# A change to a kernel

A Trainium2 kernel in Tile. Each change is traced through the code before it is run; then its result is given, and at the end why.

## The inputs

From the reference program:

~~~python
D_MODEL = 1024
BATCH = 1
SEQ = 1024
DEPTH = 1
EPS = 1e-6
A_HEAD_DIM = 64
A_HEADS_PER_GROUP = 4
A_GROUPS = ((128, 1), (512, 4), (2048, 16))
A_HEADS = A_HEADS_PER_GROUP * len(A_GROUPS)
A_WIDTH = A_HEADS * A_HEAD_DIM
A_OUT = A_HEADS_PER_GROUP * A_HEAD_DIM
A_ROT_DIM = A_HEAD_DIM // 4
A_ROPE_THETA = 500000.0
B_HEADS = 8
B_NOPE = 64
B_ROPE = 32
B_QK = B_NOPE + B_ROPE
B_V = 64
B_Q_RANK = 512
B_KV_RANK = 256
B_ROPE_THETA = 10000.0
B_BLOCK = 128
B_OUT = B_HEADS * B_V
D_FF = 4 * D_MODEL
IN_A = 3 * A_WIDTH
IN_B = B_Q_RANK + B_KV_RANK + B_ROPE
IN_G = 2 * D_MODEL
IN_TOTAL = IN_A + IN_B + IN_G
kernel_name = "hybrid_dilated_swa_mla_block"
_drawn_inputs = setup_inputs
def setup_inputs(seed: int = 0) -> dict:
    key = jax.random.key(seed)
    ks = jax.random.split(key, 18)
    f = jnp.float32
    def w(k, shape):
        return jax.random.normal(k, shape, f) * (shape[0] ** -0.5)
    def gain(k, n):
        return 1.0 + 0.05 * jax.random.normal(k, (n,), f)
    return {
        "x": jax.random.normal(ks[0], (BATCH, SEQ, D_MODEL), f),
        "norm_mix_pre": gain(ks[1], D_MODEL),
        "w_in": w(ks[2], (D_MODEL, IN_TOTAL)),
        "b_gate": 0.02 * jax.random.normal(ks[3], (IN_G,), f),
        "mla_q_norm": gain(ks[4], B_Q_RANK),
        "mla_w_uq": w(ks[5], (B_Q_RANK, B_HEADS * B_QK)),
        "mla_kv_norm": gain(ks[6], B_KV_RANK),
        "mla_w_ukv": w(ks[7], (B_KV_RANK, B_HEADS * (B_NOPE + B_V))),
        "w_o_a": w(ks[8], (A_OUT, D_MODEL)),
        "w_o_b": w(ks[9], (B_OUT, D_MODEL)),
        "w_out": w(ks[10], (D_MODEL, D_MODEL)),
        "norm_mix_post": gain(ks[11], D_MODEL),
        "norm_mlp_pre": gain(ks[12], D_MODEL),
        "w_ff1": w(ks[13], (D_MODEL, D_FF)),
        "w_ff2": w(ks[14], (D_FF, D_MODEL)),
        "norm_mlp_post": gain(ks[15], D_MODEL),
    }
def setup_inputs(seed=0):
    import zlib
    import numpy as np
    out = dict(_drawn_inputs(seed))
    spreads = {}
    factors = {'b_gate': 8.0}
    for name, (base, spread) in spreads.items():
        noise = np.random.default_rng([zlib.crc32(name.encode()), seed]).standard_normal(out[name].shape)
        drawn = base * np.exp(spread * noise) if base else spread * noise
        out[name] = __import__('jax').numpy.asarray(drawn.astype(out[name].dtype))
    for name, factor in factors.items():
        out[name] = (out[name] * factor).astype(out[name].dtype)
    return out
~~~

## The kernel

This version passes the check below. Parts that the changes do not touch are left out, as marked.

~~~python
from contextlib import ExitStack
import numpy as np
import concourse.bass as bass
import concourse.tile as tile
from concourse import mybir
from concourse.masks import make_identity
from concourse._compat import with_exitstack
F32 = mybir.dt.float32
F32R = mybir.dt.float32r
AF = mybir.ActivationFunctionType
ALU = mybir.AluOpType
AX = mybir.AxisListType
P = 128
S = 1024
D = 1024
KT = D // P
TT = S // P
EPS = 1e-6
BIG = 3.0e38
NEG = -1.0e30
HA = 64
NJ = 4
NQK = 384
QR, KVR, ROPE = 512, 256, 32
BH, BQK, BV = 8, 96, 64
A_SCALE = HA ** -0.5
B_SCALE = BQK ** -0.5
DFF = 4096
def f32(ap):
    return ap.bitcast(F32)
class Filler:
    def __init__(self, gen):
        self.gen, self.credit = gen, 0.0
    def run(self, ns):
        self.credit += ns
        while self.credit > 0 and self.gen is not None:
            try:
                self.credit -= next(self.gen)
            except StopIteration:
                self.gen = None
    def unit(self):
        while self.gen is not None:
            try:
                if next(self.gen) == 0:
                    break
            except StopIteration:
                self.gen = None
        self.credit = 0.0
@with_exitstack
def tile_hybrid_block(ctx: ExitStack, tc: tile.TileContext, a: dict):
    nc = tc.nc
    V, C, G, PE, SP = nc.vector, nc.scalar, nc.gpsimd, nc.tensor, nc.sync
    def pool(stack, name, side="left", **kw):
        return stack.enter_context(tc.tile_pool(name=name, bufs=1, side=side, reuse_waits="tile", **kw))
    def psum_pool(stack, name):
        return stack.enter_context(tc.tile_pool(name=name, bufs=1, space=bass.MemoryType.PSUM, reuse_waits="tile"))
    ctx.enter_context(tc.manual_schedule())
    const = pool(ctx, "const")
    dram = ctx.enter_context(tc.tile_pool(name="dram", bufs=1, space=bass.MemoryType.DRAM))
    zg = [dram.tile([P, S], F32, name=f"zg{i}") for i in range(2 * KT)]
    hd = [dram.tile([P, D], F32, name=f"hd{i}") for i in range(TT)]
    ud = [dram.tile([P, S], F32, name=f"ud{i}") for i in range(DFF // P)]
    st_ps = ExitStack()
    ps = [psum_pool(st_ps, "psA")]
    def wide(name, tag="w", bufs=1):
        return ps[0].tile([P, 1024], F32, tag=tag, name=name, bufs=bufs)
    nbank = [3]
    def bank(name, tag="n", bufs=None):
        return ps[0].tile([P, 512], F32, tag=tag, name=name, bufs=bufs or nbank[0])
    def split(hi, lo, src, sub=None):
        C.copy(hi, src)
        (sub or V).tensor_sub(lo, src, f32(hi))
    def mm3(out, lhs, rhs, first, last):
        (lh, ll), (rh, rl) = lhs, rhs
        PE.matmul(out, lh, rh, start=first, stop=False)
        PE.matmul(out, lh, rl, start=False, stop=False)
        PE.matmul(out, ll, rh, start=False, stop=last)
    gpre = const.tile([P, KT], F32, name="gpre")
    SP.dma_start(gpre, a["g_pre"])
    ident = const.tile([P, P], F32, name="ident")
    make_identity(nc, ident)
    mhalf = const.tile([P, TT], F32, name="mhalf")
    G.memset(mhalf, -0.5)
    bgate = const.tile([P, 2 * KT], F32, name="bgate")
    r = const.tile([P, TT], F32, name="r")
    rr = const.tile([P, TT], F32, name="rr")
    r1 = const.tile([P, TT], F32, name="r1")
    r2 = const.tile([P, TT], F32, name="r2")
    def rsqrt(out, v):
        G.tensor_tensor(out, v, mhalf[:, :v.shape[1]], op=ALU.pow)
    st_oA, st_oB = ExitStack(), ExitStack()
    oA_pool = pool(st_oA, "oA", "right")
    oA = oA_pool.tile([P, 2, S], F32, name="oA")
    rbc = oA_pool.tile([P, S], F32, name="rbc")
    st_xT = ExitStack()
    xT_pool = pool(st_xT, "xT", "right")
    xh = [xT_pool.tile([P, S], F32R, name=f"xh{k}") for k in range(KT)]
    xl = [xT_pool.tile([P, S], F32R, name=f"xl{k}") for k in range(KT)]
    st_w = ExitStack()
    pw = pool(st_w, "pw")
    def fetch(src, rp=pw, bufs=3):
        raw = rp.tile([P, 1024], F32, tag="raw", name="raw", bufs=bufs)
        m = src.shape[-1]
        SP.dma_start(raw[:, :m], src)
        return raw[:, :m]
    def parts(raw, tag="W", size=768, bufs=8, sub=G):
        m = raw.shape[-1]
        hi = pw.tile([P, size], F32R, tag=tag, name=f"{tag}h", bufs=bufs)
        lo = pw.tile([P, size], F32R, tag=tag, name=f"{tag}l", bufs=bufs)
        split(hi[:, :m], lo[:, :m], raw, sub)
        return hi, lo
    def parts_g(raw, sub=G):
        return parts(raw, "wg", 1024, 4, sub)
    class Weight:
        def __init__(self, src, step):
            n = src.shape[-1]
            self.step, self.per = step, (768 // step) * step
            self.src = [src[:, c:min(c + self.per, n)] for c in range(0, n, self.per)]
            self.raw, self.chunks = [], []
        def fetch(self, n=1, **kw):
            for _ in range(n):
                if len(self.raw) < len(self.src):
                    self.raw.append(fetch(self.src[len(self.raw)], **kw))
        def split(self, n=1, sub=G):
            for _ in range(n):
                if len(self.chunks) < len(self.src):
                    if len(self.raw) == len(self.chunks):
                        self.fetch()
                    self.chunks.append(parts(self.raw[len(self.chunks)], sub=sub))
        def __call__(self, i, w=None, o=0):
            c, j = divmod(i * self.step, self.per)
            return tuple(t[:, j + o:j + o + (w or self.step)] for t in self.chunks[c])
    st0 = ExitStack()
    p0 = pool(st0, "p0")
    ss = const.tile([P, TT], F32, name="ss")
# ... lines 136 to 142 left out
    xrow = [fetch(a["x"][t * P:(t + 1) * P, :], p0, 20) for t in range(TT)]
    SP.dma_start(bgate, a["b_gate"])
    for k in range(KT):
        if k % 2 == 0:
            w0.split()
        C.activation(xh[k], xraw[k], AF.Copy, scale=gpre[:, k:k + 1])
# ... lines 149 to 160 left out
        C.activation(xrow[t], xrow[t], AF.Square, accum_out=ss[:, s1])
# ... lines 162 to 167 left out
    ca = pa.tile([P, TT, 16], F32, name="ca")
    sa = pa.tile([P, TT, 16], F32, name="sa")
    madd = pa.tile([P, 256], F32, name="madd")
    m01 = pa.tile([P, 512], F32, name="m01")
    padd = pa.tile([P, P], F32, name="padd")
    p01 = pa.tile([P, P], F32, name="p01")
    SP.dma_start(ca, a["cos_a"])
    SP.dma_start(sa, a["sin_a"])
    SP.dma_start(madd, a["band_add"])
    SP.dma_start(m01, a["band_01"])
    SP.dma_start(padd, a["par_add"])
    SP.dma_start(p01, a["par_01"])
    def tokens(ap, g, b):
        if g == 0:
            return ap[:, b * P:(b + 1) * P]
        d = 4 if g == 1 else 8
        v = ap.rearrange("p (i d) -> p d i", d=d)
        if g == 1:
            return v[:, b // 2, (b % 2) * P:(b % 2 + 1) * P]
        return v[:, b, :]
    QT = pa.tile([HA + 1, 3, S], F32, name="QT")
    KTt = pa.tile([HA + 1, 3, S], F32, name="KTt")
    def rope_a(t, pp):
        tk = pa.tile([P, NQK], F32, tag="tok", name="tok", bufs=3)
        C.activation(tk, pp[:, :NQK], AF.Copy, scale=r[:, t:t + 1])
        v = tk.rearrange("p (h d) -> p h d", d=HA)
        t1 = pa.tile([P, 6, 16], F32, tag="rt", name="rt1", bufs=2)
        t2 = pa.tile([P, 6, 16], F32, tag="rt2", name="rt2", bufs=2)
        bc = lambda x: x.unsqueeze(1).to_broadcast([P, 6, x.shape[-1]])
        V.tensor_mul(t1, v[:, :, 0:16], bc(ca[:, t, :]))
        V.tensor_mul(t2[:, :, 0:8], v[:, :, 8:16], bc(sa[:, t, 0:8]))
        V.tensor_mul(t2[:, :, 8:16], v[:, :, 0:8], bc(sa[:, t, 8:16]))
        V.tensor_add(v[:, :, 0:16], t1, t2)
        return tk
    def turn_a(t, tk):
        tok = slice(t * P, (t + 1) * P)
        pt = bank("ps_qkT")
        for i in range(3):
            PE.transpose(pt[:, i * P:(i + 1) * P], tk[:, i * P:(i + 1) * P], ident)
        pv = pt[:, :3 * P].rearrange("p (h t) -> p h t", h=3)
        C.copy(QT[0:HA, :, tok], pv[0:HA])
        V.tensor_copy(KTt[0:HA, :, tok], pv[HA:P])
    chores = []
# ... lines 211 to 225 left out
    def proj_v(g, w, after=None):
        for b in range(TT):
            if b % 2 == 0:
                vtile = pa.tile([P, 2, 384], F32, tag="v", name=f"v_{g}_{b}", bufs=12)
# ... lines 230 to 241 left out
    def gate_steps():
# ... lines 243 to 246 left out
        for n in range(2 * KT):
# ... lines 248 to 253 left out
            for hf in range(2):
# ... lines 255 to 266 left out
                z = zp[0].tile([P, 512], F32, tag="pA", name="z", bufs=zp[1])
                V.tensor_mul(z, pp, rbc[:, tok])
                SP.dma_start(zg[n][:, tok], z)
                yield 651 if hf == 0 else 0
    gates = Filler(gate_steps())
    mg = pa.tile([P, 3, TT], F32, name="mg")
    def band(b, n):
        return (64 if b == 0 else 0), (192 if b == n - 1 else 256)
    def other(ap, g, b):
        n = TT if g == 0 else 2
        bb = b if g == 0 else b % 2
        lo, hi = band(bb, n)
        t0 = bb * P - 64 + lo
        if g == 0:
            return ap[:, t0:t0 + hi - lo]
        return ap.rearrange("p (i d) -> p d i", d=4)[:, b // 2, t0:t0 + hi - lo]
    def rounded(g):
        qh = pa.tile([HA, S], F32R, tag="qh", name="qh", bufs=1)
        kh = pa.tile([HA, S], F32R, tag="kh", name="kh", bufs=1)
        V.tensor_copy(qh, QT[0:HA, g, :])
        C.copy(kh, KTt[0:HA, g, :])
        return qh, kh
    def maxima(g, b0, qh, kh):
# ... lines 290 to 301 left out
        for b, dst, mask, m in todo:
            junk = pa.tile([P, 256], F32, tag="junk", name="junk", bufs=1)
            V.tensor_tensor_reduce(out=junk[:, :m], in0=dst, in1=mask, scale=1.0, scalar=-BIG,
                                   op0=ALU.add, op1=ALU.max, accum_out=mg[:, g, b:b + 1])
    def shift_a(g):
        row = QT[HA:HA + 1, 0, :]
        for hf in range(2):
# ... lines 309 to 313 left out
            if g == 0:
                C.copy(row[:, hf * 512:hf * 512 + 512], src)
            else:
                d = 4 if g == 1 else 8
                mine = row.rearrange("p (i d) -> p i d", d=d)[:, :, hf * d // 2:(hf + 1) * d // 2]
                V.tensor_max(mine, src.rearrange("p (d i) -> p i d", d=d // 2), mine)
        if g == 2:
            C.copy(QT[HA:HA + 1, 1, :], row)
            V.tensor_copy(QT[HA:HA + 1, 2, :], row)
    def attend_a(j):
# ... lines 324 to 337 left out
        def pv(g, b, rhs, out, bk):
            lhsT = vt[g, b // 2][:, b % 2, pr * 192 + e * 64:pr * 192 + e * 64 + P]
            PE.matmul(out, lhsT, rhs, start=bk not in seen, stop=False, skip_group_check=True)
            seen.add(bk)
        def scores(g, b0):
            pq = bank("ps_sA")
            pt = pa.tile([P, 512], F32, tag="pA", name="pA", bufs=4)
# ... lines 345 to 398 left out
        mine, its = (slice(0, 64), slice(64, 128)) if e == 0 else (slice(64, 128), slice(0, 64))
        C.copy(oA[mine, pr], po[mine])
        if e == 0:
            Lp[0] = pw.tile([P, 1024], F32, tag="raw", name="Lp", bufs=3)
        V.tensor_copy(Lp[0][mine], po[its])
        if e == 1:
            L = Lp[0]
            def norm(c):
                V.reciprocal(L[:, c:c + 256], L[:, c:c + 256])
                V.tensor_mul(oA[:, pr, c:c + 256], oA[:, pr, c:c + 256], L[:, c:c + 256])
            chores.extend(lambda c=c: norm(c) for c in range(0, S, 256))
    Lp = [None]
    wv1 = Weight(a["w_v"][1], 256)
# ... lines 412 to 431 left out
    for g in (1, 2):
# ... lines 433 to 435 left out
        t_ = pa.tile([P, TT], F32, name=f"r_g{g}")
# ... lines 437 to 466 left out
    kvh = pkv.tile([P, 2, S], F32R, name="kvh")
    kvl = pkv.tile([P, 2, S], F32R, name="kvl")
    Qtok = pb.tile([P, TT, BH * BQK], F32, name="Qtok")
    kpe = pb.tile([P, TT, ROPE], F32, name="kpe")
    st1 = ExitStack()
    p1 = pool(st1, "p1")
    cb = p1.tile([P, TT, 32], F32, name="cb")
    sb = p1.tile([P, TT, 32], F32, name="sb")
    SP.dma_start(cb, a["cos_b"])
    SP.dma_start(sb, a["sin_b"])
    qh = p1.tile([P, 4, S], F32R, name="qh")
    ql = p1.tile([P, 4, S], F32R, name="ql")
    gq = p1.tile([P, QR], F32, name="gq")
    gkv = p1.tile([P, KVR], F32, name="gkv")
    SP.dma_start(gq, a["g_q"].partition_broadcast(P))
    SP.dma_start(gkv, a["g_kv"].partition_broadcast(P))
    def rope_b(v, c, s, n):
        t1 = p1.tile([P, n, 32], F32, tag="rb", name="rb1", bufs=2)
        t2 = p1.tile([P, n, 32], F32, tag="rc", name="rb2", bufs=2)
        V.tensor_mul(t1, v, c)
        V.tensor_mul(t2[:, :, 0:16], v[:, :, 16:32], s[:, :, 0:16])
        V.tensor_mul(t2[:, :, 16:32], v[:, :, 0:16], s[:, :, 16:32])
        V.tensor_add(v, t1, t2)
    def low_rank(parts, rank, gain, dh, dl, extra=0):
        nb = rank // P
        late = []
        def turn(t, qn):
            tok = slice(t * P, (t + 1) * P)
            pt = bank("ps_lrT")
            for i in range(nb):
                PE.transpose(pt[:, i * P:(i + 1) * P], qn[:, i * P:(i + 1) * P], ident)
            split(dh[:, :, tok], dl[:, :, tok], pt[:, :rank].rearrange("p (k t) -> p k t", k=nb))
        for t in range(TT):
# ... lines 500 to 504 left out
            qn = p1.tile([P, QR], F32, tag="qn", name="qn", bufs=3)
            fac = p1.tile([P, 2], F32, tag="fac", name="fac", bufs=3)
# ... lines 507 to 517 left out
            if len(late) > 1:
                turn(*late.pop(0))
        return lambda: turn(*late.pop(0))
    zp[:] = p1, 2
    wq0 = Weight(a["w_q"][:, :3072], 256)
# ... lines 523 to 533 left out
    def w_half(i):
        return lambda k: wq0(2 * k + i) if k < 6 else tuple(t[:, (2 * k + i - 12) * 256:][:, :256] for t in wq1)
    gates.unit()
    gates.unit()
# ... lines 538 to 546 left out
    def up_q(t):
        tok = slice(t * P, (t + 1) * P)
        for c in range(2):
            pp = bank("ps_uq", "d")
            for k in range(4):
                mm3(pp[:, :384], (qh[:, k, tok], ql[:, k, tok]), wuq(k, 384, c * 384), k == 0, k == 3)
            C.copy(Qtok[:, t, c * 384:(c + 1) * 384], pp[:, :384])
        bc = lambda x: x[:, t, :].unsqueeze(1).to_broadcast([P, BH, 32])
        rope_b(Qtok[:, t, :].rearrange("p (h d) -> p h d", d=BQK)[:, :, 64:96], bc(cb), bc(sb), BH)
    for t in range(TT):
# ... lines 557 to 560 left out
    NR = BQK + 1
    KTh = [pk_.tile([NR, S], F32R, name=f"KTh{i}") for i in range(3)]
    KTl = [pk_.tile([NR, S], F32R, name=f"KTl{i}") for i in range(3)]
    QTh = [pk_.tile([NR, S], F32R, name=f"QTh{i}") for i in range(2)]
    QTl = [pk_.tile([NR, S], F32R, name=f"QTl{i}") for i in range(2)]
# ... lines 566 to 572 left out
    def keys_b(pr, hf, tag="d"):
        tok = slice(hf * 512, hf * 512 + 512)
        pp = bank("ps_kB", tag)
        for k in range(2):
            o = slice(k * 512 + pr * P, k * 512 + pr * P + P)
            mm3(pp, (wuk[0][:, o], wuk[1][:, o]), (kvh[:, k, tok], kvl[:, k, tok]), k == 0, k == 1)
        def take(e):
            i = (2 * pr + e) % 3
            split(KTh[i][0:64, tok], KTl[i][0:64, tok], pp[e * 64:e * 64 + 64])
        return take
    def queries_b(h, hf):
        e = h % 2
        tok = slice(hf * 512, hf * 512 + 512)
        pq = bank("ps_qB", "d")
        for t in range(4):
            PE.transpose(pq[0:BQK, t * P:(t + 1) * P], Qtok[:, hf * 4 + t, h * BQK:(h + 1) * BQK], ident)
        split(QTh[e][0:BQK, tok], QTl[e][0:BQK, tok], pq[0:BQK])
    mx = {}
    def max_b(h, t):
        if t == 0:
            mx[h] = pk_.tile([P, 2, TT], F32, tag="mx", name="mx", bufs=2)
        for hf in range(2):
            pq = bank("ps_mB", "d")
            PE.matmul(pq, QTh[h % 2][0:BQK, t * P:(t + 1) * P],
                      KTh[h % 3][0:BQK, hf * 512:hf * 512 + 512], start=True, stop=True)
            V.reduce_max(mx[h][:, hf, t:t + 1], pq, axis=AX.X)
        if t == TT - 1:
            V.tensor_max(mx[h][:, 0], mx[h][:, 0], mx[h][:, 1])
    def shift_b(h, hf):
        pq = bank("ps_mBT", "d")
        for t in range(4):
            PE.transpose(pq[0:NR, t * P:(t + 1) * P], mx[h][:, 0, hf * 4 + t:hf * 4 + t + 1].to_broadcast([P, NR]), ident)
        C.copy(QTh[h % 2][96:97, hf * 512:hf * 512 + 512], pq[96:97])
    take = [keys_b(0, hf, "n") for hf in range(2)]
    toks = [slice(hf * 512, hf * 512 + 512) for hf in range(2)]
# ... lines 608 to 611 left out
    for hf in range(2):
        C.copy(KTh[0][64:96, toks[hf]], pks[hf][0:ROPE])
        take[hf](0)
    for hf in range(2):
# ... lines 616 to 639 left out
    oB = oB_pool.tile([P, 4, S], F32, name="oB")
    stM = ExitStack()
    pm_ = pool(stM, "pm")
    def values_b(bt, b):
# ... lines 644 to 648 left out
        for u in range(2):
            vtile = pm_.tile([P, 2, 192], F32R, tag="vB", name=f"vB_{bt}_{b}_{u}", bufs=24)
# ... lines 651 to 656 left out
    def scores_b(h, b, hf, on_act):
# ... lines 658 to 660 left out
        pf = pm_.tile([P, 512], F32, tag="pf", name="pf", bufs=2)
        ph = pm_.tile([P, 512], F32R, tag="ph", name="ph", bufs=4)
        pl = pm_.tile([P, 512], F32R, tag="pl", name="pl", bufs=4)
        C.activation(pf, pq, AF.Exp, scale=B_SCALE)
        if on_act:
            C.copy(ph, pf)
        else:
            V.tensor_copy(ph, pf)
        G.tensor_sub(pl, pf, f32(ph))
        return ph, pl
    def end_b(h, hf, po):
        c = slice(hf * 512, hf * 512 + 512)
        mine, its = (slice(0, 64), slice(64, 128)) if h % 2 == 0 else (slice(64, 128), slice(0, 64))
        if h % 2 == 0 and hf == 0:
            LpB[h // 2] = pw.tile([P, 1024], F32, tag="raw", name="LpB", bufs=3)
        C.copy(oB[mine, h // 2, c], po[mine])
        V.tensor_copy(LpB[h // 2][mine, c], po[its])
    def norm_b(pr, c, n=P, rows=slice(0, P)):
        c = slice(c * n, c * n + n)
        V.reciprocal(LpB[pr][rows, c], LpB[pr][rows, c])
        if rows.stop == P:
            V.tensor_mul(oB[:, pr, c], oB[:, pr, c], LpB[pr][:, c])
    LpB, pos = {}, {}
    late = []
    def values_times(h, b, hf, ph, pl):
        if b == 0:
            pos[h, hf] = bank("ps_oB", "o", 2)
        o = slice((h % 2) * 64, (h % 2) * 64 + P)
        vtile = vB[h // 2, b]
        mm3(pos[h, hf], (vtile[:, 0, o], vtile[:, 1, o]), (ph, pl), b == 0, b == TT - 1)
        if b == TT - 1:
            end_b(h, hf, pos[h, hf])
    w_o = []
    oh, ol = {}, {}
    def parts_out(i, src, hi, lo):
        oh[i], ol[i] = hi, lo
        split(hi, lo, src)
    def halves_out(i, src):
        for hf in range(2):
            hi, lo = [pw.tile([P, 768], F32R, tag="W", name="ohw", bufs=8)[:, :512] for _ in range(2)]
            parts_out((i, hf), src[:, hf * 512:hf * 512 + 512], hi, lo)
    def wg_out(i, steps):
        wg = [pw.tile([P, 1024], F32R, tag="wg", name="ohg", bufs=4) for _ in range(2)]
        steps.append(lambda: parts_out(2 + i, oB[:, i], *wg))
    for h in range(BH):
        odd = h % 2
        side = [[] for _ in range(2 * TT)]
        first = 6 if odd else 3
        if h + 1 < BH:
            for hf in range(2):
                if odd:
                    side[2 * hf].append(lambda hf=hf: take.__setitem__(hf, keys_b((h + 1) // 2, hf)))
                    for e in range(2):
                        side[2 * hf + e].append(lambda hf=hf, e=e: take[hf](e))
                side[3 * odd + hf].append(lambda hf=hf: queries_b(h + 1, hf))
                side[(14 if odd else 12) + hf].append(lambda hf=hf: shift_b(h + 1, hf))
            for t in range(TT):
                side[first + t].append(lambda t=t: max_b(h + 1, t))
        else:
            wg_out(1, side[6])
            side[11].append(lambda: halves_out(4, oB[:, 2]))
            side[0].append(lambda: w_o.append(fetch(a["w_o"][0])))
            side[3].append(lambda: w_o.append(parts(w_o.pop())))
            side[4].append(lambda: w_o.append(fetch(a["w_o"][1])))
            side[13].append(lambda: w_o.append(parts(w_o.pop())))
            for c in range(TT):
                side[3 + c + c // 3].append(lambda c=c: norm_b(3, c, rows=slice(0, 64)))
        if h == 5:
            wg_out(0, side[5])
        if h == 6:
            for i in range(2):
                side[2 * i].append(lambda i=i: parts_out(i, oA[:, i], kvh[:, i], kvl[:, i]))
        if h == 0:
            for b in range(TT):
                side[b].append(lambda b=b: values_b(0, b))
        if h == 2:
            for b in range(TT):
                side[2 * b + 1].append(lambda b=b: values_b(1, b))
        if h > 1:
            if not odd:
                for c in range(5):
                    side[11 + c].append(lambda c=c: norm_b(h // 2 - 1, c))
            else:
                for c in range(5, TT):
                    side[(c - 4 if h == 7 else c + 8)].append(lambda c=c: norm_b((h - 2) // 2, c))
        for i in range(2 * TT):
            b, hf = divmod(i, 2)
# ... lines 748 to 757 left out
        V.reciprocal(LpB[3][64:, n], LpB[3][64:, n])
        G.tensor_mul(oB[:, 3, n], oB[:, 3, n], LpB[3][:, n])
    stM.close()
    stK.close()
    stB.close()
    st_ps.close()
    st_ps = ExitStack()
    ps[0] = psum_pool(st_ps, "psE")
    stG = ExitStack()
    pg = pool(stG, "pg")
    last_h = pg.tile([P, S], F32R, name="last_h")
    last_l = pg.tile([P, S], F32R, name="last_l")
    oh[5], ol[5] = last_h, last_l
    def signal(f, hf):
        tok = slice(hf * 512, hf * 512 + 512)
        sg = []
        for i in range(2):
            s_ = pg.tile([P, 512], F32, tag="sg", name="sg", bufs=12)
            SP.dma_start(s_, zg[2 * f + i][:, tok])
            sg.append(s_)
        return sg
    def sigmoids(f):
        for hf in range(2):
            for i, s_ in enumerate(sgs[f, hf]):
                C.activation(s_, s_, AF.Sigmoid, bias=bgate[:, i * KT + f:i * KT + f + 1])
    def parts_w(raw):
        hi, lo = [pg.tile([P, 768], F32R, tag="wo", name="wog", bufs=4) for _ in range(2)]
        split(hi, lo, raw, G)
        return hi, lo
    sgs = {(f, hf): signal(f, hf) for f in range(2) for hf in range(2)}
    sigmoids(0)
    for c in range(4):
        n = slice(c * 256, c * 256 + 256)
        split(last_h[:, n], last_l[:, n], oB[:, 3, n], G)
    st_oB.close()
    st_oA.close()
    st_act = ExitStack()
    act_pool = pool(st_act, "act", "right")
    acth = act_pool.tile([P, KT, S], F32R, name="acth")
    actl = act_pool.tile([P, KT, S], F32R, name="actl")
    st_wo = ExitStack()
    pwo = pool(st_wo, "pwo", "right")
    def parts_o(raw, p, bufs, sub=G):
        hi = p.tile([P, 1024], F32R, tag="wo", name="woh", bufs=bufs)
        lo = p.tile([P, 1024], F32R, tag="wo", name="wol", bufs=bufs)
        split(hi, lo, raw, sub)
        return [(hi[:, :512], lo[:, :512]), (hi[:, 512:], lo[:, 512:])]
    def product(pp, f, hf, ks, w, first, last):
        tok = slice(hf * 512, hf * 512 + 512)
        for k in ks:
            c = slice(k * P, (k + 1) * P)
            o = (oh[k, hf], ol[k, hf]) if k == 4 else (oh[k][:, tok], ol[k][:, tok])
            mm3(pp, (w[0][:, c], w[1][:, c]), o, k == first, k == last)
    def mix(f, hf, pa_, pb_):
        tok = slice(hf * 512, hf * 512 + 512)
        sg = sgs.pop((f, hf))
        for i, pp in enumerate((pa_, pb_)):
            V.tensor_mul(sg[i], pp, sg[i])
        V.tensor_add(sg[0], sg[0], sg[1])
        C.copy(acth[:, f, tok], sg[0])
        G.tensor_sub(actl[:, f, tok], sg[0], f32(acth[:, f, tok]))
    wo = []
    pend = []
    def finish(f, w, pp):
        for hf in range(2):
            product(pp[hf][1], f, hf, range(5, 6), w, 2, 5)
            mix(f, hf, *pp[hf])
    raw_o = {f: fetch(a["w_o"][f]) for f in (2,)}
    for f in range(KT):
        if f + 2 < KT:
            for hf in range(2):
                sgs[f + 2, hf] = signal(f + 2, hf)
        if f + 3 < KT:
            raw_o[f + 3] = fetch(a["w_o"][f + 3])
        if f in (2, 3, 4, 5):
            raw_wo = fetch(a["w_out"][0, f - 2])
        pp = [[bank("ps_o", "n", 8) for _ in range(2)] for _ in range(2)]
        for hf in range(2):
            product(pp[hf][0], f, hf, range(2), w_o[f], 0, 1)
        for hf in range(2):
            product(pp[hf][1], f, hf, range(2, 5), w_o[f], 2, 5)
        if f + 1 < KT:
            sigmoids(f + 1)
        pend.append((f, w_o[f], pp))
        if f:
            for q in pend:
                finish(*q)
            pend = []
        if f + 2 < KT:
            w_o.append(parts_w(raw_o[f + 2]))
        if f in (2, 3, 4, 5):
            wo += parts_o(raw_wo, pwo, 8)
    stG.close()
    st_kv.close()
    st_w.close()
    st_ps.close()
    st_ps = ExitStack()
    ps[0] = psum_pool(st_ps, "psF")
    st_q = ExitStack()
    pq_ = pool(st_q, "pq")
    gain = pq_.tile([P, D], F32, name="gain")
    SP.dma_start(gain, a["g_mlp"].partition_broadcast(P))
    HD, HF = KT // 2, DFF // 2 // P
    NOP = 17
    def fetch_f(src, p=None, tag="raw", bufs=4):
        raw = (p or pq_).tile([P, 1024], F32, tag=tag, name="raw_f", bufs=bufs)
        SP.dma_start(raw, src)
        return raw
    def op_parts(src, sub=G):
        hi = pq_.tile([P, 512], F32R, tag="op", name="oph", bufs=NOP)
        lo = pq_.tile([P, 512], F32R, tag="op", name="opl", bufs=NOP)
        split(hi, lo, src, sub)
        return hi, lo
    stO = ExitStack()
    po_ = pool(stO, "po")
    gpost = po_.tile([P, D], F32, name="gpost")
    sq = const.tile([P, 4, TT], F32, name="sq")
    SP.dma_start(gpost, a["g_post"].partition_broadcast(P))
    h1 = [po_.tile([P, 512], F32, name=f"h1_{t}") for t in range(TT)]
    wo1 = []
    xts = {}
    def out_mm(nh, t, w):
        tok = slice(t * P, (t + 1) * P)
        pp = bank("ps_mix", "n", 4)
        for k in range(KT):
            mm3(pp, (acth[:, k, tok], actl[:, k, tok]), w[k], k == 0, k == KT - 1)
        return pp
    def mean_rsqrt(out, i, t):
        s1 = slice(t, t + 1)
        V.tensor_scalar(sq[:, i, s1], sq[:, i, s1], 1.0 / D, EPS, op0=ALU.mult, op1=ALU.add)
        rsqrt(out[:, s1], sq[:, i, s1])
    def junk():
        return po_.tile([P, D], F32, tag="junk", name="junk2")
    def residual(t, pp, eng):
        s1 = slice(t, t + 1)
        o = po_.tile([P, 512], F32, tag="o2", name="o2", bufs=1)
        V.scalar_tensor_tensor(h1[t], h1[t], r1[:, s1], gpost[:, :512], op0=ALU.mult, op1=ALU.mult)
        eng.tensor_add(xts[t][:, :512], h1[t], xts[t][:, :512])
        V.scalar_tensor_tensor(o, pp, r1[:, s1], gpost[:, 512:], op0=ALU.mult, op1=ALU.mult)
        V.tensor_add(xts[t][:, 512:], o, xts[t][:, 512:])
        C.activation(junk(), xts[t], AF.Square, accum_out=sq[:, 2, s1])
        SP.dma_start(hd[t], xts[t])
    def norm_h(t):
        V.scalar_tensor_tensor(xts[t], xts[t], r2[:, t:t + 1], gain, op0=ALU.mult, op1=ALU.mult)
    def turn_h(t, xt):
        pt = wide("ps_hT", bufs=2)
        for k in range(KT):
            PE.transpose(pt[:, k * P:(k + 1) * P], xt[:, k * P:(k + 1) * P], ident)
        return pt.rearrange("p (k t) -> p k t", k=KT)
    def keep(t, src, k0=0):
        tok = slice(t * P, (t + 1) * P)
        C.copy(acth[:, k0:, tok], src[:, k0:])
        return lambda: V.tensor_sub(actl[:, k0:, tok], src[:, k0:], f32(acth[:, k0:, tok]))
    for t in range(TT):
        pp = out_mm(0, t, wo)
        if t == TT - 1:
            for i in range(2):
                wo1 += parts_o(fetch_o[i], pwo, 8, V)
        C.copy(h1[t], pp)
        C.activation(pp, pp, AF.Square, accum_out=sq[:, 0, t:t + 1])
        if t in (1, 3):
            wo1 += parts_o(fetch_o, po_, 4)
        if t in (0, 2):
            fetch_o = fetch_f(a["w_out"][1, t // 2])
        if t == 4:
            fetch_o = [fetch_f(a["w_out"][1, i]) for i in (2, 3)]
    def fetch_x(t):
        xts[t] = fetch_f(a["x"][t * P:(t + 1) * P, :], tag="x")
    raw1, ops1, s1s = {}, {}, {}
    nz = [4]
    late1 = {}
    def fetch_w1(f):
        raw1[f] = fetch_f(a["w_ff1"][f])
    def parts_x(f):
        ops1["a11", f] = op_parts(raw1[f][:, :512])
        ops1["a12", f] = op_parts(raw1[f][:, 512:])
    def times(out, w, b, first, last):
        for k in range(HD):
            c = slice(k * P, (k + 1) * P)
            (wh, wl), (bh, bl) = w, b(k)
            PE.matmul(out, wh[:, c], bh, start=first and k == 0, stop=False, skip_group_check=True)
            PE.matmul(out, wh[:, c], bl, start=False, stop=False, skip_group_check=True)
            PE.matmul(out, wl[:, c], bh, start=False, stop=k == HD - 1, skip_group_check=True)
    def half(i, j):
        tok = slice(j * 512, j * 512 + 512)
        return lambda k: (acth[:, i * HD + k, tok], actl[:, i * HD + k, tok])
    def tmp(tag="tS", bufs=8):
        return pw_.tile([P, 512], F32, tag=tag, name=tag, bufs=bufs)
    def work():
        return tmp("wk", 7)
    def relu2(f, j, z):
        o = pq_.tile([P, 512], F32, tag="uo", name="uo", bufs=4)
        V.scalar_tensor_tensor(o, z, 0.0, z, op0=ALU.max, op1=ALU.mult)
        SP.dma_start(ud[f][:, j * 512:j * 512 + 512], o)
    def p1_1(f):
        pa_ = bank("ps_z1", "n", nz[0])
        times(pa_, ops1.pop(("a11", f)), half(0, 0), True, True)
        s1s[f] = [pa_]
    def take_1(f):
        s1s[f].append(work())
        C.copy(s1s[f][1], s1s[f][0])
    def p2_1(f):
        pa_ = s1s[f][0]
        times(pa_, ops1.pop(("a12", f)), half(1, 0), False, True)
    def out_1(f):
        z = work()
        C.copy(z, s1s[f][0])
        relu2(f, 0, z)
    def sums_1(f, new=tmp):
        (a11, _), (a21, a22) = raw_1(f), raw_1(f + HF)
        sa, sb_ = new(), new()
        V.tensor_add(sa, a21, a22)
        V.tensor_sub(sb_, sa, a11)
        return sa, sb_
    def raw_1(f):
        return raw1[f][:, :512], raw1[f][:, 512:]
    def parts_1(f, x):
        (a11, a12), (a21, a22) = raw_1(f), raw_1(f + HF)
        if x:
            ops1["a11", f] = op_parts(a11)
        s1, s2 = sums_1(f)
        yield
        ops1["s2", f] = op_parts(s2)
        ops1["s1", f] = op_parts(s1)
        yield
        if x:
            ops1["a12", f] = op_parts(a12)
        yield from parts_1b(f, s2)
    def parts_1b(f, s2):
        (a11, a12), (a21, a22) = raw_1(f), raw_1(f + HF)
        s3, s4 = tmp(), tmp()
        V.tensor_sub(s3, a11, a21)
        V.tensor_sub(s4, a12, s2)
        yield
        ops1["s3", f] = op_parts(s3)
        ops1["s4", f] = op_parts(s4)
        yield
        ops1["a22", f] = op_parts(a22)
        yield
    def unit_y(f, x=None):
        g = f + HF
        if x:
            p1_1(f)
            take_1(f)
        pa_, s1 = s1s[f]
        pb_, pc_ = bank("ps_zb", "b", 3), bank("ps_zc", "c", 3)
        times(pb_, ops1.pop(("s2", f)), tT(0), True, True)
        u2 = work()
        V.tensor_add(u2, s1, pb_)
        yield
        times(pc_, ops1.pop(("s1", f)), half(0, 1), True, True)
        s15 = work()
        V.tensor_add(s15, s1, pc_)
        if x:
            p2_1(f)
            out_1(f)
        yield
        times(pb_, ops1.pop(("s3", f)), tT(1), False, True)
        V.tensor_add(s15, s15, pb_)
        relu2(g, 1, s15)
        yield
        times(pc_, ops1.pop(("s4", f)), half(1, 1), False, True)
        V.tensor_add(u2, u2, pc_)
        relu2(f, 1, u2)
        yield
        times(pb_, ops1.pop(("a22", f)), tT(2), False, True)
        V.tensor_add(s1, s1, pb_)
        relu2(g, 0, s1)
        yield
    sq4 = lambda x: x.rearrange("p (k t) -> p k t", k=HD)
    def whole_b(b, i):
        tk = slice(b * P, (b + 1) * P)
        r_ = sq4(tmp())
        G.tensor_add(r_, f32(acth[:, i * HD:(i + 1) * HD, tk]), f32(actl[:, i * HD:(i + 1) * HD, tk]))
        return r_
    def copy_12(src):
        t3 = sq4(tmp())
        C.copy(t3, src[:, :HD])
        return t3
    def spread(t, src, t3, r11, r21):
        b = t - HD
        tk, tok = slice(b * P, (b + 1) * P), slice(t * P, (t + 1) * P)
        p22 = src[:, HD:]
        t1, t2 = [sq4(tmp()) for _ in range(2)]
        V.tensor_sub(t1, t3, r11)
        V.tensor_sub(t2, p22, t1)
        V.tensor_sub(t3, p22, t3)
        G.tensor_sub(r21, r21, t2)
        again = [whole_b(b + 1, 0)] if b + 1 < HD else []
        for s_, hi, lo, eng in ((t2, Th[0][:, :, tk], Tl[0][:, :, tk], V), (t1, acth[:, :HD, tok], actl[:, :HD, tok], V),
                                (t3, Th[1][:, :, tk], Tl[1][:, :, tk], V), (r21, Th[2][:, :, tk], Tl[2][:, :, tk], G)):
            split(hi, lo, s_, eng)
        return again + [whole_b(b + 1, 1)] if again else None
    def tT(i):
        return lambda k: (Th[i][:, k], Tl[i][:, k])
    fetch_x(0)
    pps, turned = {}, {}
    fill = [(p1_1, 0, 1), (p1_1, 2, 3), (p2_1, 0, 1), (p2_1, 2, 3)]
    for t in range(TT + 4):
        if t + 1 < TT:
            fetch_x(t + 1)
        if t < TT:
            pps[t] = out_mm(1, t, wo1)
            C.activation(junk()[:, :512], pps[t], AF.Square, accum_out=sq[:, 1, t:t + 1])
            V.tensor_add(sq[:, 0, t:t + 1], sq[:, 0, t:t + 1], sq[:, 1, t:t + 1])
            mean_rsqrt(r1, 0, t)
        else:
            do, *fs = fill[t - TT]
            for f in fs:
                do(f)
        low = None
        if 3 <= t < TT + 3:
            src = turn_h(t - 3, xts.pop(t - 3))
            turned[t - 3] = src
            if t > TT and t - 3 > HD + 1:
                b12.append(copy_12(src))
            low = keep(t - 3, src, 0 if t - 3 < HD else HD)
        loads = 3 <= t < 7
        if loads:
            parts_x(t - 3)
        if 1 <= t <= TT:
            residual(t - 1, pps.pop(t - 1), V if loads else G)
        if low and t < TT:
            low()
        if t == TT:
            stO.close()
            st_wo.close()
            st_T = ExitStack()
            pT_ = pool(st_T, "pT", "right")
            Th = [pT_.tile([P, HD, 512], F32R, name=f"Th{i}") for i in range(3)]
            Tl = [pT_.tile([P, HD, 512], F32R, name=f"Tl{i}") for i in range(3)]
            st_w2 = ExitStack()
            pw_ = pool(st_w2, "pw2")
            again = [whole_b(0, i) for i in range(2)]
            b12 = [copy_12(turned[HD])]
            b12.append(copy_12(turned[HD + 1]))
        if TT <= t < TT + 2:
            take_1(2 * (t - TT))
            take_1(2 * (t - TT) + 1)
        if 2 <= t < TT + 2:
            norm_h(t - 2)
        if 1 <= t <= TT:
            mean_rsqrt(r2, 2, t - 1)
        if low and t == TT:
            low()
        if TT <= t:
            again = spread(t - 4, turned.pop(t - 4), b12.pop(0), *again)
            if t == TT:
                s1, s2 = sums_1(0, work)
                ops1["s2", 0] = op_parts(s2)
                ops1["s1", 0] = op_parts(s1)
            if low and t > TT:
                low()
            if t == TT + 3:
                for f in range(4):
                    out_1(f)
            if t == TT + 3:
                for _ in parts_1b(0, sums_1(0)[1]):
                    pass
        if 2 <= t < 6:
            fetch_w1(t - 2)
        if 6 <= t < 10:
            fetch_w1((0, HF, 1, 1 + HF)[t - 6])
    SP.dma_start(gain, a["g_last"].partition_broadcast(P))
    CHUNKS = [[0]] + [[c, c + 1] for c in range(1, HF - 1, 2)] + [[HF - 1]]
    NCH = len(CHUNKS) - 1
    ru, rw, ts, tt = {}, {}, {}, {}
    ops2 = {}
    def fetch_2(c, i):
        if i < 2 * len(CHUNKS[c]):
            f = CHUNKS[c][i // 2] + (i % 2) * HF
            even = c % 2 == 0
            ru[c, i] = fetch_f(ud[f], *((pq_, "x") if even else (p2_, "ru")))
            rw[c, i] = fetch_f(a["w_ff2"][f * P:(f + 1) * P, :], *((pq_, "raw") if even else (p2_, "rw")))
    ORDER = (1, 6, 5, 2, 3, 7, 4)
    def parts_2(c, n, p):
        (a11, a21), (a12, a22) = [(r_[:, :512], r_[:, 512:]) for r_ in (ru[c, 2 * p], ru[c, 2 * p + 1])]
        (b11, b12), (b21, b22) = [(r_[:, :512], r_[:, 512:]) for r_ in (rw[c, 2 * p], rw[c, 2 * p + 1])]
        if n == 6:
            ts[c, p], tt[c, p] = [tmp(), tmp()], [work(), work()]
        if n == 1:
            return a11, b11
        if n == 2:
            return a12, b21
        (s1, s2), (t1, t2) = ts[c, p], tt[c, p]
        if n == 6:
            V.tensor_add(s1, a21, a22)
            G.tensor_sub(t1, b12, b11)
            V.tensor_sub(s2, s1, a11)
            G.tensor_sub(t2, b22, t1)
            return s2, t2
        if n == 5:
            return s1, t1
        if n == 3:
            V.tensor_sub(s2, a12, s2)
            return s2, b22
        if n == 7:
            V.tensor_sub(s1, a11, a21)
            G.tensor_sub(t1, b22, b12)
            return s1, t1
        G.tensor_sub(t2, b21, t2)
        return a22, t2
    NOW = 10
    steps2 = [(c, n) for c in range(NCH) for n in ORDER]
    def ready_2(i):
        if i >= len(steps2):
            yield
            return
        c, n = steps2[i]
        src = [parts_2(c, n, p) for p in range(len(CHUNKS[c]))]
        right = (pq_, "op", NOP) if c == 0 and n in (1, 6) else (p2_, "opw", NOW)
        todo = []
        for p in range(len(src)):
            for x, (q, tag, bufs), eng in zip(src[p], ((pq_, "op", NOP), right), (V, G)):
                hi = q.tile([P, 512], F32R, tag=tag, name="oph", bufs=bufs)
                lo = q.tile([P, 512], F32R, tag=tag, name="opl", bufs=bufs)
                C.copy(hi, x)
                todo.append((eng, hi, lo, x))
            ops2[c, n, p] = [(t_[1], t_[2]) for t_ in todo[-2:]]
        yield
        for eng, hi, lo, x in todo:
            eng.tensor_sub(lo, x, f32(hi))
    st_ps.close()
    st_ps = ExitStack()
    ps[0] = psum_pool(st_ps, "psZ")
    nz[0] = 2
    for f in range(HF):
        x = f >= 4
        if f + 2 < HF:
            fetch_w1(f + 2)
            fetch_w1(f + 2 + HF)
        more = parts_1(f + 1, f + 1 >= 4) if f + 1 < HF else iter(())
        for i, _ in enumerate(unit_y(f, x)):
            next(more, None)
            if f == HF - 1:
                fetch_2(0, i)
        if f == HF - 1:
            for i in range(2):
                for _ in ready_2(i):
                    pass
    st_T.close()
    st_act.close()
    st_2 = ExitStack()
    p2_ = pool(st_2, "p2", "right")
    R1, R5, R6 = [p2_.tile([P, HD, 512], F32, name=f"R{i}") for i in (1, 5, 6)]
    R23, R47 = [p2_.tile([P, HD, D], F32, name=f"R{i}") for i in (23, 47)]
    R = {1: R1, 5: R5, 6: R6, 2: R23[:, :, :512], 3: R23[:, :, 512:], 4: R47[:, :, :512], 7: R47[:, :, 512:]}
    st_ps.close()
    st_ps = ExitStack()
    ps[0] = psum_pool(st_ps, "psY")
    def product_2(c, n, b, py, first=True):
        for p in range(len(CHUNKS[c])):
            (lh, ll), (rh, rl) = ops2[c, n, p]
            col = slice(b * P, (b + 1) * P)
            out = py[:, (b % 2) * 512:(b % 2) * 512 + 512]
            for l, r_, e in ((lh, rh, 0), (lh, rl, 1), (ll, rh, 2)):
                PE.matmul(out, l[:, col], r_, start=first and p == 0 and e == 0, stop=p == len(CHUNKS[c]) - 1 and e == 2,
                          skip_group_check=True)
    sf = const.tile([P, 3, TT], F32, name="sf")
    hres = {}
    def end_sum(t, y, h=None):
        j = p2_.tile([P, D], F32, tag="junk", name="j2")
        c = slice(0, D) if h is None else slice(h * 512, h * 512 + 512)
        C.activation(j[:, c], y[:, c], AF.Square, accum_out=sf[:, h or 0, t:t + 1])
    def end_scale(t):
        s1 = slice(t, t + 1)
        if t == TT - 1:
            V.tensor_add(sf[:, 0, s1], sf[:, 0, s1], sf[:, 1, s1])
        V.tensor_scalar(sf[:, 0, s1], sf[:, 0, s1], 1.0 / D, EPS, op0=ALU.mult, op1=ALU.add)
        rsqrt(sf[:, 2, s1], sf[:, 0, s1])
    def end_norm(t, c):
        y = ys[t]
        V.scalar_tensor_tensor(y[:, c], y[:, c], sf[:, 2, t:t + 1], gain[:, c], op0=ALU.mult, op1=ALU.mult)
    def end_store(t, c, eng):
        y = ys[t]
        eng.tensor_add(y[:, c], y[:, c], hres[t][:, c])
        SP.dma_start(a["out"][t * P:(t + 1) * P, c], y[:, c])
    def both(eng, x, y):
        eng.tensor_add(x, x, y)
    uo, wo2 = {}, {}
    def parts_u(c, j):
        n = slice(j * 512, j * 512 + 512)
        uo[j] = [op_parts(ru[c, i][:, n], V) for i in range(2)]
    def parts_w2(c):
        for i in range(2):
            for nh in range(2):
                x = rw[c, i][:, nh * 512:nh * 512 + 512]
                hi, lo = [p2_.tile([P, 512], F32R, tag="opw", name="oph", bufs=NOW) for _ in range(2)]
                split(hi, lo, x, G)
                wo2[i, nh] = hi, lo
    for i, (c, n) in enumerate(steps2):
        k = i % len(ORDER)
        last = c == NCH - 1
        more = ready_2(i + 2)
        next(more)
        for j in range(2):
            py = wide("ps_y", bufs=4)
            for b in (2 * j, 2 * j + 1):
                product_2(c, n, b, py)
            py2 = py.rearrange("p (b c) -> p b c", b=2)
            acc = R[n][:, 2 * j:2 * j + 2]
            if c:
                V.tensor_add(acc, acc, py2)
            elif j:
                V.tensor_copy(acc, py2)
            else:
                C.copy(acc, py2)
            next(more, None)
        if k < 4:
            fetch_2(c + 1, k)
        if last:
            if n == 1:
                both(G, R[2], R[1])
            if n == 6:
                both(V, R[6], R[1])
            if n == 5:
                both(G, R[3], R[5])
                both(V, R[3], R[6])
                both(V, R[7], R[6])
            if n == 7:
                parts_w2(NCH)
            if n == 4:
                parts_u(NCH, 0)
                parts_u(NCH, 1)
                both(V, R[4], R[7])
                both(V, R[7], R[5])
            if n in (7, 4):
                for t in range(4) if n == 7 else range(4, TT):
                    hres[t] = fetch_f(hd[t], *((pq_, "x" if t < 2 else "raw") if t < 4 else (p2_, "ru")))
    whole, halves = slice(0, D), [slice(0, 512), slice(512, D)]
    ys = [R23[:, b] for b in range(HD)] + [R47[:, b] for b in range(HD)]
    for t in range(TT):
        if t:
            end_scale(t - 1)
        col = slice(t % HD * P, t % HD * P + P)
        py = wide("ps_y", bufs=4)
        for nh in range(2):
            ns = slice(nh * 512, nh * 512 + 512)
            for i in range(2):
                uh, ul = uo[t // HD][i]
                mm3(py[:, ns], (uh[:, col], ul[:, col]), wo2[i, nh], i == 0, i == 1)
        if t < TT - 1:
            V.tensor_add(ys[t], ys[t], py)
            end_sum(t, ys[t])
        else:
            for nh in range(2):
# ... lines 1304 to 1316 left out
def _tables():
    pos = np.arange(S, dtype=np.float32)
    def cs(theta, rot):
        half = rot // 2
        inv = np.float32(theta) ** (-(np.arange(half, dtype=np.float32) * np.float32(2.0) / np.float32(rot)))
        ang = (pos[:, None] * inv.astype(np.float32)[None, :]).astype(np.float64)
        c, s = np.cos(ang).astype(np.float32), np.sin(ang).astype(np.float32)
        lay = lambda x: np.ascontiguousarray(x.reshape(TT, P, rot).transpose(1, 0, 2))
        return lay(np.concatenate([c, c], 1)), lay(np.concatenate([-s, s], 1))
    ca, sa = cs(500000.0, 16)
# ... lines 1327 to 1331 left out
    return {
        "cos_a": ca, "sin_a": sa, "cos_b": cb, "sin_b": sb,
        "band_add": np.where(band, f(0), f(NEG)).astype(f),
        "band_01": np.tile(band.astype(f), (1, 2)),
# ... lines 1336 to 1338 left out
def _kmajor(w, n):
    k, m = w.shape
    return np.ascontiguousarray(w.reshape(k // P, P, m // n, n).transpose(2, 1, 0, 3).reshape(m // n, P, (k // P) * n))
def _layout(i):
    x = i["x"][0]
    w_in = i["w_in"]
    col = lambda v: np.ascontiguousarray(v.reshape(-1, P).T)
    qk = w_in[:, :1536].reshape(D, 2, 12, HA)
    w_qk = np.stack([_kmajor(np.concatenate([qk[:, s, h] for h in (j, j + 4, j + 8) for s in (0, 1)], 1), NQK)[0]
# ... lines 1348 to 1368 left out
def kernel(**inputs):
# ... lines 1370 to 1373 left out
    for name, v in _layout({k: np.asarray(v) for k, v in inputs.items()}).items():
        arrays[f"in_{name}"] = v
        aps[name] = nc.dram_tensor(f"in_{name}", v.shape, mybir.dt.from_np(v.dtype), kind="ExternalInput").ap()
    aps["out"] = nc.dram_tensor("out_0", (S, D), F32, kind="ExternalOutput").ap()
# ... lines 1378 to 1382 left out
~~~

## The check

Each version is built for the chip and then run in the instruction-level simulator with its race detector on. The run must end, and the outputs must be finite and agree with the reference within bounds. A version can fail by a data race, a semaphore race, a deadlock, NaN or inf, wrong values, a read of memory that it has not written, or a refusal by the build. The simulator fills memory that was never written with NaN and refuses most reads of bytes that still belong to an earlier tile. Tile gives a tile its slot at its first write; tiles of one tag take their slots in the order in which the code first writes them, while other ready work may be reordered; a deadlock over slots is found when the kernel is built. The race detector takes semaphore waits and drains, with what follows from them, as order. Queue order serves between TensorE's matmuls and transposes, except in the row-tile case below; on another engine it does not order a compute instruction's write after an earlier compute instruction's read, whatever the distance. It also counts as data races, when nothing orders them, two engines on one PSUM bank and 32-partition quadrant, reads included; two matmuls from different row tiles of one tiling mode into one bank and quadrant; and two Pool instructions in which different Q7 cores both read or both write the same 16 partitions, the cores being counted from each operand's start partition. A wait on an engine's compute instruction covers its earlier compute instructions. Most reads of SBUF or PSUM bytes last written under another tensor's name are refused, padding included.

## Change 1, to the kernel above

~~~diff
--- before.py
+++ after.py
@@ -962,7 +962,7 @@
     def out_1(f):
         z = work()
         C.copy(z, s1s[f][0])
-        relu2(f, 0, z)
+        return lambda: relu2(f, 0, z)
     def sums_1(f, new=tmp):
         (a11, _), (a21, a22) = raw_1(f), raw_1(f + HF)
         sa, sb_ = new(), new()
@@ -1010,7 +1010,7 @@
         V.tensor_add(s15, s1, pc_)
         if x:
             p2_1(f)
-            out_1(f)
+            out_1(f)()
         yield
         times(pb_, ops1.pop(("s3", f)), tT(1), False, True)
         V.tensor_add(s15, s15, pb_)
@@ -1051,7 +1051,7 @@
     def tT(i):
         return lambda k: (Th[i][:, k], Tl[i][:, k])
     fetch_x(0)
-    pps, turned = {}, {}
+    pps, turned, outs = {}, {}, []
     fill = [(p1_1, 0, 1), (p1_1, 2, 3), (p2_1, 0, 1), (p2_1, 2, 3)]
     for t in range(TT + 4):
         if t + 1 < TT:
@@ -1101,6 +1101,8 @@
         if low and t == TT:
             low()
         if TT <= t:
+            if t == TT + 3:
+                outs = [out_1(f) for f in range(4)]
             again = spread(t - 4, turned.pop(t - 4), b12.pop(0), *again)
             if t == TT:
                 s1, s2 = sums_1(0, work)
@@ -1108,9 +1110,9 @@
                 ops1["s1", 0] = op_parts(s1)
             if low and t > TT:
                 low()
-            if t == TT + 3:
-                for f in range(4):
-                    out_1(f)
+            for out in outs:
+                out()
+            outs = []
             if t == TT + 3:
                 for _ in parts_1b(0, sums_1(0)[1]):
                     pass
~~~

### Trace

1. The diff, hunk by hunk.
 - `out_1`: still takes `z = work()` (tag "wk", `bufs=7`, [128,512] F32) and copies on ScalarE; returns `relu2(f, 0, z)` as a lambda.
 - `unit_y`: calls `out_1(f)()`.
 - The dictionary line gains `outs`, an empty list.
 - In the `TT <= t` block, at t = TT+3 = 11, four `out_1` calls now precede `spread`.
 - The old loop of four `out_1` calls becomes a run of the stored lambdas after `spread` and `low`, then `outs` is cleared.

2. `unit_y`: `out_1(f)()` emits `C.copy(z, s1s[f][0])` and then `relu2` with nothing between. This is the same instruction sequence as earlier, so the hunk is neutral.

3. List handling. For t = 8, 9, 10, `outs` is [] and the loop does nothing. At t = 11 it holds four lambdas. Each was built inside its own `out_1` call, so `f` and `z` are bound per call; no late-binding fault. No stale lambda can run twice, since t = 11 is the last trip.

4. Do the moved copies read finished PSUM? At t = 10, `fill[2]` runs `p2_1(0)` and `p2_1(1)`; at t = 11, `fill[3]` runs `p2_1(2)` and `p2_1(3)`, at the top of the trip. The copies come later in the same trip. Each reads its own "n" bank, `nz[0]` = 4, written under that tile's name. Tile's dependency tracking puts the matmul before the copy. ScalarE may read PSUM and write F32 SBUF, so the operands are legal.

5. Count of "wk" tiles in order of first write, seven slots.
 - t = 8: `take_1(0)`, `take_1(1)` write A0, A1. Then `sums_1(0, work)` writes sa, sb. Total 4.
 - t = 9: `take_1(2)`, `take_1(3)` write A2, A3. Total 6.
 - t = 10: none.
 - t = 11: z0, z1, z2, z3. Total 10.
 The later `sums_1(0)` at t = 11 uses the default `tmp`, tag "tS", so it adds none.

6. Which of these are free at t = 11? sa and sb are last read by the two `op_parts` calls at t = 8, so both slots come back. A0 to A3 are `s1s[f][1]`, read by `s1 = s1s[f]` in `unit_y(0..3)`, which begin only after the loop; they stay live. Three slots therefore remain for four z tiles: the seventh, sa's and sb's.

7. Before the change, how did four fit? z0's copy was followed at once by `relu2(0, 0, z0)`, its last reader. By z3, z0's slot could be freed, and z3's copy waited only on a VectorE instruction written before it. Seven slots sufficed.

8. After the change: z0, z1, z2 take the three slots. z3's copy needs a fourth. Candidates are z0, z1, z2 (released by their `relu2`, now written after `spread`) or A0 to A3 (released in `unit_y`, later still). Every possible release follows z3's copy in the code.

9. Can the release nevertheless run earlier than z3's copy? The kernel opens `tc.manual_schedule()`, so the written order is taken as each engine's order. VectorE and ScalarE queues are strict FIFO, as the Trainium skill's PSUM page states. At t = 11, `spread` runs `split(hi, lo, s_, eng)`: `C.copy(hi, src)` on ScalarE, then `V.tensor_sub(lo, ...)`. Those ScalarE copies stand behind z3's copy. The VectorE subtractions need them, and `relu2(0)` stands behind the subtractions on VectorE. So z3's copy waits for `relu2(0)`, which waits for `spread`'s VectorE subtractions, which wait for `spread`'s ScalarE copies, which wait for z3's copy. A closed cycle.

10. Would it dissolve under reordering? Were the scheduler free to lift `relu2(0)` above `spread`, z0 would be released and z3 could follow. The manual schedule and the hand interleaving argue against that freedom.

11. Other tags: `relu2` takes "uo", `bufs=4`, four tiles written in turn, each released by its store; unchanged. `spread` uses "tS", untouched. Addresses and spaces do not grow.

12. Weighing: no race, stale read or illegal operand appears. The shortage of one "wk" slot is certain under written order and closes a cycle through ScalarE and VectorE. The forecast is a deadlock over slots, found while the kernel is built; the residual doubt is the reordering of step 10.

Verdict before the run: it deadlocks (chance of passing: 7 in 100).

### Result

The version deadlocked.

~~~text
DeadlockException: Deadlock detected!
Tile wk_9920 (needed by I-9921, InstTensorCopy from kernel.py::964) is waiting for a slot of tag 'wk' (without tag= or offset=, a tile's tag is its name) of pool 'pw2' (bufs=7); all of that tag's slots are held by wk_9731, wk_9733, wk_9809, wk_9811, wk_9914, wk_9916, wk_9918.
If the tiles on a line above must be live at the same time, raise bufs= for their tag or give some of them another tag.
  line 1380, in kernel: with tile.TileContext(nc) as tc:
~~~

## Trying a fix

Steps 5 to 9 found this. In the message, `wk_9920` is z3, refused to I-9921, the copy of line 964. The seven holders are A0 to A3 (`wk_9731`, `wk_9733`, `wk_9809`, `wk_9811`) and z0 to z2 (`wk_9914`, `wk_9916`, `wk_9918`). One release must precede z3.

~~~diff
--- before.py
+++ after.py
@@ -1103,5 +1103,7 @@
         if TT <= t:
             if t == TT + 3:
-                outs = [out_1(f) for f in range(4)]
+                outs = [out_1(f) for f in range(3)]
+                outs.pop(0)()
+                outs.append(out_1(3))
             again = spread(t - 4, turned.pop(t - 4), b12.pop(0), *again)
             if t == TT:
~~~

`relu2(0, 0, z0)` is now written before z3's copy and needs only z0 and a free "uo" tile, so z0's slot returns without `spread`. All four copies stay ahead of `spread`, and three `relu2` calls stay behind it. Seven "wk" slots suffice and no pool grows. The stores keep their order, and `unit_y` asks for "wk" tiles only after z1 to z3 have their last reads. A second, hidden shortage seems unlikely. Chance of passing: 93 in 100.

The patched version passed the check.

The run confirms that seven "wk" slots suffice once `relu2(0, 0, z0)` precedes z3's copy; the patched version was not run on a chip. The patch cures the fault and gives up deferring one of four `relu2` calls: z3's copy, and the ScalarE work behind it, waits for that call. An eighth slot in `work()`, if space allows, or another tag for some of the tiles, as the message offers, would be another repair.

## Why change 1 failed

The rule that decides the case comes from the check and the message: a tile gets its slot at its first write, and a tag's tiles are first written in code order, so a write that finds every slot held needs a release that does not itself wait for that write. In the passing kernel `relu2(f, 0, z)` directly followed each copy, which gave such a release in time.

On a chip. The build stops while the instructions are being ordered, so no program exists and nothing reaches a chip.

The trace in hindsight. The forecast was right, and for the real cause. Steps 5 to 8 decided it: four live `take_1` tiles plus four z tiles make eight against seven slots. Step 9 gave the cycle through `spread`. Its reading of `tc.manual_schedule()` as fixing the written order was an inference about the builder; the result supports it and settles step 10's doubt, since no reordering freed z0 before z3's copy. No step rested on left-out lines.

To carry over. When a change defers the last reads of a tag's tiles past later first writes of that tag, count the tiles of the tag that are live together, including long-held ones of other helpers, against `bufs`, and where a write finds every slot held, check that some release can come without waiting for that write.
